# A change to a kernel

A Trainium2 kernel in raw Bass. Each change is traced through the code before it is run; then its result is given, and at the end why.

## The inputs

From the reference program:

~~~python
D_MODEL = 1024
BATCH = 1
SEQ = 1024
DEPTH = 2
CHUNK = 64
N_MIXERS = 2
N_SB_LAYERS = (DEPTH + 1) // 2
N_CV_LAYERS = DEPTH // 2
SB_HEADS = 16
SB_HEAD_DIM = D_MODEL // SB_HEADS
Q_BLOCK = 128
CONV_WIDTH = 31
N_EXPERTS = 16
N_GROUPS = 4
EXPERTS_PER_GROUP = N_EXPERTS // N_GROUPS
TOP_K = 2
D_EXPERT = 512
EXPERT_BLOCK = 256
NORM_EPS = 1e-6
kernel_name = "hybrid_stickbreak_conformer_groupmoe"
_drawn_inputs = setup_inputs
def setup_inputs(seed: int = 0) -> dict:
    key = jax.random.key(seed)
    ks = jax.random.split(key, 24)
    D, F, E = D_MODEL, D_EXPERT, N_EXPERTS
    nrm = lambda k, shape, s: jax.random.normal(k, shape, jnp.float32) * s
    return {
        "x": nrm(ks[0], (BATCH, SEQ, D), 1.0),
        "c": nrm(ks[1], (BATCH, D), 1.0),
        "norm1_g": 1.0 + nrm(ks[2], (DEPTH, D), 0.02),
        "norm2_g": 1.0 + nrm(ks[3], (DEPTH, D), 0.02),
        "w_ada": nrm(ks[4], (DEPTH, D, 6 * D), 0.5 * D ** -0.5),
        "b_ada": nrm(ks[5], (DEPTH, 6 * D), 0.02),
        "sb_w_qkv": nrm(ks[6], (N_SB_LAYERS, D, 3 * D), D ** -0.5),
        "sb_w_o": nrm(ks[7], (N_SB_LAYERS, D, D), D ** -0.5),
        "cv_w_in": nrm(ks[8], (N_CV_LAYERS, D, 2 * D), D ** -0.5),
        "cv_b_in": nrm(ks[9], (N_CV_LAYERS, 2 * D), 0.02),
        "cv_w_dw": nrm(ks[10], (N_CV_LAYERS, CONV_WIDTH, D), CONV_WIDTH ** -0.5),
        "cv_b_dw": nrm(ks[11], (N_CV_LAYERS, D), 0.02),
        "cv_ln_g": 1.0 + nrm(ks[12], (N_CV_LAYERS, D), 0.02),
        "cv_ln_b": nrm(ks[13], (N_CV_LAYERS, D), 0.02),
        "cv_w_out": nrm(ks[14], (N_CV_LAYERS, D, D), D ** -0.5),
        "cv_b_out": nrm(ks[15], (N_CV_LAYERS, D), 0.02),
        "w_router": nrm(ks[16], (D, E), D ** -0.5),
        "b_router": nrm(ks[17], (E,), 0.01),
        "moe_w_gate": nrm(ks[18], (DEPTH, E, D, F), D ** -0.5),
        "moe_w_up": nrm(ks[19], (DEPTH, E, D, F), D ** -0.5),
        "moe_w_down": nrm(ks[20], (DEPTH, E, F, D), F ** -0.5),
        "final_g": 1.0 + nrm(ks[21], (D,), 0.02),
    }
def setup_inputs(seed=0):
    import zlib
    import numpy as np
    out = dict(_drawn_inputs(seed))
    spreads = {}
    factors = {'cv_b_in': 4.233,
     'cv_b_dw': 3.283,
     'cv_ln_g': 3.633,
     'cv_ln_b': 4.353,
     'cv_b_out': 3.555,
     'final_g': 2.75}
    for name, (base, spread) in spreads.items():
        noise = np.random.default_rng([zlib.crc32(name.encode()), seed]).standard_normal(out[name].shape)
        drawn = base * np.exp(spread * noise) if base else spread * noise
        out[name] = __import__('jax').numpy.asarray(drawn.astype(out[name].dtype))
    for name, factor in factors.items():
        out[name] = (out[name] * factor).astype(out[name].dtype)
    return out
~~~

## The kernel

This version passes the check below. Parts that the changes do not touch are left out, as marked.

~~~python
from contextlib import ExitStack
import concourse.bass as bass
from concourse import mybir
P = 128
T, D, F, E = 1024, 1024, 512, 16
HEADS, HD = 16, 64
TT, DC = T // P, D // P
GROUPS, EPG = 4, 4
CW = 31
EPS = 1e-6
PIECE = DC * 512
ADA = 12
# ... lines 13 to 17 left out
QUARTERS = P // UNIT
# ... lines 19 to 22 left out
QUARTER = D // QUARTERS
FIRST = 5
TILES = (FIRST, TT - FIRST)
WIDTH = (P * FIRST, T - P * FIRST)
TAPS = 4
TAP_SETS = 8
SUMMED = [(0, 3), (1, 0), (1, 1), (1, 2), (1, 3)]
# ... lines 30 to 38 left out
def trunk(nc, x, c_col, b_ada, final_g, vec_cols, b_out, b_router, w_router, w_ada, w_qkv, w_o, w_in, w_out,
# ... lines 40 to 47 left out
    with ctx:
# ... lines 49 to 56 left out
        bcA, bcB, bcC = sb("bcA", [P, D]), sb("bcB", [P, D]), sb("bcC", [P, D])
        pbuf = sb("pbuf", [P, 2, D + 2])
        oT = sb("oT", [P, DC, P])
        ident, ones, upper = sb("ident", [P, P]), sb("ones", [P, P]), sb("upper", [P, P])
# ... lines 61 to 69 left out
        ss, rstd = sb("ss", [P, TT]), sb("rstd", [P, TT])
# ... lines 71 to 73 left out
        wts = sb("wts", [P, 2, TT])
# ... lines 75 to 79 left out
        ln_var, ln_rstd, ln_shift = (sb(f"ln_{k}", [P, TT]) for k in ("var", "rstd", "shift"))
# ... lines 81 to 86 left out
        hbuf = [pbuf[:, 0, 0:D], pbuf[:, 1, 0:D], bcA[:, :], bcB[:, :]]
        def hrow(n, t):
            return kv[:, D * t:D * (t + 1)] if n == 1 else hbuf[t % 4]
# ... lines 90 to 110 left out
        tap_sums = [bcB[:, 0:WIDTH[0]], pflat[:, 1648:1648 + WIDTH[1]]] + [late_sums[:, b, :] for b in range(3)]
        w_tap = iota_i[:, :].bitcast(f32)
        fold = maskb[:, :].bitcast(f32)[:, 0:32]
        o_ += 2 * WIDTH[0]
        cv = kv[:, o_:o_ + 2 * WIDTH[0]].rearrange("p (b t) -> p b t", b=2)
        y_new = kv[:, o_:o_ + D]
        scT = oT[:, 0:2, :]
        hflat = hT[:, :, :].rearrange("p c t -> p (c t)")
        xg = [hflat[:, QUARTER * u:QUARTER * (u + 1)] for u in range(2)]
        xs = hflat[:, 768:768 + QUARTER]
        xs_c = xs.rearrange("p (c t) -> p c t", c=DC)
        xT = hflat[:, 512:768].rearrange("p (c t) -> p c t", c=DC)
        sg, ha, haT = hflat[:, 1024:1152], hflat[:, 1152:1280], hflat[:, 1280:1408]
        yo = [hflat[:, 1792 + QUARTER * u:1792 + QUARTER * (u + 1)] for u in range(2)]
        spare = kv[:, 3 * PIECE:4 * PIECE]
        wset = [[ring[:, 0, :], ring[:, 1, :]], [kv[:, 0:PIECE], kv[:, PIECE:2 * PIECE]],
                [hflat[:, DC * P * 4:DC * P * 8], spare]]
        wdown = [[ring[:, 2, D * f:D * (f + 1)] for f in range(QUARTERS)],
                 [kv[:, 2 * PIECE + D * f:2 * PIECE + D * (f + 1)] for f in range(QUARTERS)],
# ... lines 130 to 136 stand in the diff
        high_hot = hots[:, 6 * TT * UNIT:6 * TT * UNIT + 2 * TT * TABLE].rearrange("p (n b) -> p n b", b=TABLE)
        def tmp(n, w=E):
            return spare[:, n * P:n * P + TT * w].rearrange("p (t e) -> p t e", t=TT)
        route_both, route_run, reset = (
            spare[:, n * P:n * P + E * (TT + 1)].rearrange("p (e t) -> p e t", t=TT + 1) for n in (24, 26, 28))
        ps = ctx.enter_context(nc.psum_tensor("ps", [P, 8 * 512], f32))
        def bank(b, n=1):
            return ps[:, 512 * b:512 * (b + n)]
        const_made, quarters_made = sem("const_made"), sem("quarters_made")
        tiles_moved, cols_loaded = [sem(f"tiles_moved{b}") for b in range(4)], sem("cols_loaded")
        x_loaded, last_loaded, out_stored = tiles_moved[0:2], tiles_moved[2:4], tiles_moved
        cond_made = sem("cond_made")
        zeros_made = sem("zeros_made")
        ada_loaded = [sem(f"ada_loaded{u}") for u in range(2)]
        first_cols_loaded, chunk_made = sem("first_cols_loaded"), sem("chunk_made")
        bias_loaded = [sem(f"bias_loaded{u}") for u in range(2)]
        row_stored = [sem(f"row_stored{u}") for u in range(2)]
        ada_used, ada_row, row_turned = sem("ada_used"), sem("ada_row"), sem("row_turned")
# ... lines 155 to 159 left out
        sq_done, h_made, h_turned, h_kept, h_kept2 = (sem("sq_done"), sem("h_made"), sem("h_turned"), sem("h_kept"),
                                                      sem("h_kept2"))
# ... lines 162 to 172 left out
        conv_turned, conv_kept, diag_made, taps_summed, taps_kept = (
            sem("conv_turned"), sem("conv_kept"), sem("diag_made"), sem("taps_summed"), sem("taps_kept"))
# ... lines 175 to 178 left out
        out_done, out_kept, out_read, out_used = sem("out_done"), sem("out_kept"), sem("out_read"), sem("out_used")
# ... lines 180 to 184 left out
        w_loaded = [[sem(f"w_loaded{s}{k}") for k in range(3)] for s in range(3)]
        warmed, idx_made, idx_next = sem("warmed"), both("idx_made"), both("idx_next")
        x_gathered = [[sem(f"x_gathered{l}{u}") for u in range(2)] for l in range(2)]
        x_turned, x_scaled, xT_kept = both("x_turned"), both("x_scaled"), both("xT_kept")
        up_done, silu_done, ha_made, haT_kept = both("up_done"), both("silu_done"), both("ha_made"), both("haT_kept")
        down_done, y_kept = both("down_done"), both("y_kept")
        stored = both("stored")
        y_gathered = [sem(f"y_gathered{b}") for b in range(4)]
        x_added, rows_stored = both("x_added"), both("rows_stored")
        y_stored = [[sem(f"y_stored{l}{u}") for u in range(2)] for l in range(2)]
        dve_step, g_loaded = sem("dve_step"), sem("g_loaded")
        final_made, lower_landed = sem("final_made"), [sem(f"lower_landed{b}") for b in range(2)]
        block = ctx.enter_context(nc.Block())
        MOD = [(0, 0, 1, 2), (0, 3, 4, 5), (1, 0, 1, 2), (1, 3, 4, 5), (0, 3, 4, 5), (1, 3, 4, 5)]
        def set_of(e):
            return e % 3 if e < E - 1 else 1
        def pieces_before(l, e):
            return l * sum(set_of(o) == set_of(e) for o in range(E)) + sum(set_of(o) == set_of(e) for o in range(e))
# ... lines 203 to 208 stand in the diff
            return sum(turn_chunks(h // HEADS) for h in range(g))
        def z_of(p, u):
            qb = p // DC
            return bank(2 * u + p % 2) if qb < TT // 2 else bank(2 * u, 2)
        def wo_bank(qb, half):
            return bank(7) if qb < TT - 1 else bank(2 + half)
        def turn_bank(n, t):
            if n == 1:
                return 4 * (t % 2)
            return (2, 4, 2, 4, 2, 0, 2, 0)[t] if n == 3 else (0, 2, 0, 2, 4, 2, 4, 2)[t] if n == 0 else 0 if t >= FIRST else 2 * (t % 2)
        def logits_bank(l, half):
            return 4 + half if l else 7 - half
        def turned_there(n, t):
            return max([k for k in range(t) if turn_bank(n, k) == turn_bank(n, t)], default=-1)
        def gates_bank(i):
            return (4, 6, 2)[2 * i % 3]
        def values_bank(i):
            return (4, 6, 2)[(2 * i + 1) % 3]
# ... lines 227 to 238 left out
        def shifted(n, q):
            w = WIDTH[SUMMED[n][0]] + TAPS * (TAP_SETS - 1)
# ... lines 241 to 252 left out
        def mod_quarter(l, j, q):
            at = (6 * l + j) * D + QUARTER * q
            return mod_dram[at:at + QUARTER].rearrange("(c r) -> r c", r=UNIT)
        def mod_col(l, j):
            return mod_dram[(6 * l + j) * D:(6 * l + j + 1) * D].rearrange("(c p) -> p c", p=P)
        def xtile(t):
            return xq[:, t, :, :].rearrange("p c j -> p (c j)")
        @block.sync
        def _(sp):
# ... lines 262 to 264 left out
            def load_x(h):
                tiles = slice(TT // 2 * h, TT // 2 * (h + 1))
# ... lines 267 to 272 left out
            for b in range(2):
                cs = slice(PIECE // 2 * b, PIECE // 2 * (b + 1))
                sp.dma_start(ada_first[3][:, cs], w_ada[3][:, cs]).then_inc(last_loaded[b], 16)
# ... lines 276 to 302 left out
            def load_down(s, src):
                for f in range(QUARTERS):
                    sp.dma_start(wdown[s][f], src[:, D * f:D * (f + 1)]).then_inc(w_loaded[s][2], 16)
# ... lines 306 to 310 left out
            def experts(l):
                if l:
# ... lines 313 to 317 left out
                    sp.wait_ge(x_turned[l], 1)
                    first_expert(l, 2, 1)
                else:
                    sp.wait_ge(x_turned[l], 1)
# ... lines 322 to 351 left out
            def load_shifted(n):
                h, c = SUMMED[n]
# ... lines 354 to 356 left out
                if n == 2:
                    sp.wait_ge(conv_turned, TURNED.index(SUMMED[0]) + 1)
# ... lines 359 to 382 left out
            sp.wait_ge(out_done, 2 * TT)
# ... lines 384 to 390 left out
            sp.dma_start(final_gain, final_g.partition_broadcast(P)).then_inc(g_loaded, 16)
            for t in range(TT):
                sp.wait_ge(final_made, t + 1)
                sp.dma_start(out[t * P:(t + 1) * P, :], hbuf[t % 4]).then_inc(out_stored[t % 4], 16)
# ... lines 395 to 397 left out
        def _(pool):
            nc.gpsimd.memset(ident[:, :], 0.0)
# ... lines 400 to 408 left out
            nc.gpsimd.affine_select(out=ident[:, :], in_=ident[:, :], compare_op=ALU.not_equal, fill=1.0, base=0,
# ... lines 410 to 427 left out
            def load_modc(n):
                l, shift, scale, gate = MOD[n]
                with nc.allow_non_contiguous_dma("a vector by its chunks, to columns"):
                    for k, j in enumerate((shift, scale)):
# ... lines 432 to 437 left out
            def load_gate(l, j):
                pool.dma_start(bcC[:, :], mod_row(l, j)).then_inc(gate_loaded, 16)
            def load_gate_quarters(l, j):
                for q in range(QUARTERS):
                    at = (6 * l + j) * D + QUARTER * q
                    pool.dma_start(bcC[UNIT * q:UNIT * (q + 1), 0:QUARTER],
                                   mod_dram[at:at + QUARTER].partition_broadcast(UNIT)).then_inc(gate_loaded, 16)
# ... lines 445 to 478 left out
            def moe(l):
# ... lines 480 to 498 left out
                with pool.Fori(0, before) as i:
                    for u in range(2):
                        pool.wait_ge(x_turned[l], 2 * i + u + 1)
# ... lines 502 to 511 left out
                for t in range(TT):
                    pool.indirect_dma_start(
                        out=y_lower[t], out_offset=None, in_=y_dram[l],
                        in_offset=bass.IndirectOffsetOnAxis(ap=dest[:, 0, t:t + 1], axis=0)).then_inc(lower_landed[t // 4], 16)
                pool.wait_ge(rows_stored[l], 1)
                for t in range(TT):
                    if t >= 4:
                        pool.wait_ge(x_added[l], t - 3)
                    pool.indirect_dma_start(
                        out=y_upper[t % 4], out_offset=None, in_=y_dram[l],
                        in_offset=bass.IndirectOffsetOnAxis(ap=dest[:, 1, t:t + 1], axis=0)).then_inc(y_gathered[t % 4], 16)
# ... lines 523 to 530 left out
            def make_taps(n):
                c = SUMMED[n][1]
                shape = [P, QUARTERS * TAP_SETS, 32]
                nc.gpsimd.tensor_tensor(tap_set.rearrange("p (s m) -> p s m", m=32),
                                        fold.unsqueeze(1).to_broadcast(shape),
                                        w_tap[:, 32 * c:32 * c + 32].unsqueeze(2).to_broadcast(shape),
                                        ALU.mult).then_inc(diag_made, 1)
            pool.wait_ge(cols_loaded, 64)
            pool.wait_ge(diag_made, 1)
            pool.wait_ge(h_made, 3 * TT)
            make_taps(0)
            for n in range(1, len(SUMMED)):
                pool.wait_ge(taps_summed, n)
                make_taps(n)
            pool.wait_ge(values_done, 2 * DC)
            pool.dma_start(b_gated, b_out.partition_broadcast(P)).then_inc(bc_loaded, 16)
            for t in range(TT):
                store_h(3, t)
            pool.wait_ge(out_used, TT)
            load_gate_quarters(1, 5)
            moe(1)
        @block.scalar
        def _(act):
            act.wait_ge(cols_loaded, 48)
# ... lines 555 to 566 stand in the diff
                nc.scalar.activation(rstd[:, t:t + tiles], ss[:, t:t + tiles], ACT.Sqrt, bias=eps[:, :],
                                     scale=1.0 / D).then_inc(root_done, tiles)
            def norm_keep(n, t):
                act.wait_ge(h_turned, TT * n + t + 1)
                for c in range(4):
                    ins = nc.scalar.activation(hT[:, c, t * P:(t + 1) * P],
                                               bank(turn_bank(n, t))[:, c * P:(c + 1) * P], ACT.Identity,
                                               bias=modc[:, n, 0, c:c + 1], scale=modc[:, n, 1, c:c + 1])
                ins.then_inc(h_kept, 1)
            def keep_scores(l, half):
                act.wait_ge(logits_done[l], half + 1)
                nc.scalar.activation(scT[:, half, :], bank(logits_bank(l, half))[:, 0:P], ACT.Sigmoid).then_inc(scT_made[l], 1)
            def keep_rows(g):
                if g >= 2:
                    act.wait_ge(row_stored[g % 2], 64 * (g // 2))
                act.wait_ge(ada_reduced, g + 1)
                nc.scalar.activation(ada_out[:, g % 2, :], bank(4 + g % 2), ACT.Copy).then_inc(row_kept, 1)
            act.wait_ge(const_made, 2)
            for h in range(2):
                act.wait_ge(x_loaded[h], 16)
                for t in range(TT // 2 * h, TT // 2 * (h + 1)):
                    square(0, t)
                roots(0, TT // 2 * h, TT // 2)
                for t in range(TT // 2 * h, TT // 2 * (h + 1)):
# ... lines 591 to 593 left out
                    else:
                        act.wait_ge(h_turned, t + 1)
                        nc.scalar.activation(hT[:, 0:4, t * P:(t + 1) * P],
                                             bank(turn_bank(0, t)).rearrange("p (c j) -> p c j", c=4), ACT.Copy
                                             ).then_inc(h_kept, 1)
            kept = 0
            for cc in range(16):
# ... lines 601 to 605 left out
                if cc < 8:
                    nc.scalar.activation(xq[:, :, cc, :], src.rearrange("p (t j) -> p t j", t=TT),
                                         ACT.Copy).then_inc(proj_kept, 1)
                else:
                    nc.scalar.activation(kT[:, cc - 8, :], src, ACT.Copy).then_inc(proj_kept, 1)
# ... lines 611 to 614 left out
            for t in range(TT):
                act.wait_ge(proj_done, 16 + 2 * (t + 1))
                nc.scalar.activation(vt[:, t, :], bank(qk_bank(t), 2), ACT.Copy).then_inc(proj_kept, 1)
            def omegas(p, u):
# ... lines 619 to 622 left out
                nc.scalar.activation(omega[:, u, 0:w], z_of(p, u)[:, 0:w], ACT.Sigmoid,
                                     scale=-HD ** -0.5).then_inc(omega_done, 1)
            def betas(p, u):
# ... lines 626 to 628 left out
                nc.scalar.activation(beta[:, u, 0:w], z_of(p, u)[:, 0:w], ACT.Sigmoid,
                                     scale=HD ** -0.5).then_inc(sig_done, 1)
            def keep_turned(p, u):
# ... lines 632 to 635 left out
                for k in range(turn_chunks(qb)):
# ... lines 637 to 639 left out
                    nc.scalar.activation(probT[p % 2][:, u, n0:n1], bank(4 + n % 2)[:, 0:n1 - n0],
                                         ACT.Copy).then_inc(probT_kept, 1)
            def keep_outputs(group):
# ... lines 643 to 646 left out
                nc.scalar.activation(oTs[qb % 2][:, 4 * half:4 * half + 4, :],
                                     bank(6).rearrange("p (c t) -> p c t", c=4), ACT.Copy).then_inc(oT_kept, 1)
            for p in range(PAIRS + 1):
# ... lines 650 to 662 left out
                    keep_outputs((p - 2) // 4)
                if p >= 19 and (p - 19) % DC == 0:
                    act.wait_ge(x_made, 2 * ((p - 19) // DC) + 2)
                    square(1, (p - 19) // DC)
            act.wait_ge(x_made, 2 * (TT - 1))
            square(1, TT - 2)
            roots(1, TT - 2)
            keep_outputs(2 * TT - 1)
            def moe(l):
                keep_scores(l, 1)
                def silu(b):
                    act.wait_ge(up_done[l], b + 1)
                    nc.scalar.activation(sg, bank(0)[:, 0:P], ACT.Silu).then_inc(silu_done[l], 1)
                def store(b, half):
                    act.wait_ge(y_kept[l], b + 2)
                    for q in range(QUARTERS):
                        act.dma_start(y_dram[l][ds(b * UNIT, UNIT), QUARTER * q:QUARTER * (q + 1)],
                                      yo[half][UNIT * q:UNIT * (q + 1), :]
# ... lines 681 to 686 stand in the diff
                with act.Fori(1, pairs) as i:
                    for u in range(2):
                        silu(2 * i + u)
                        store(2 * i + u - 1, 1 - u)
                store(2 * pairs - 1, 1)
                nc.scalar.activation(table_ahead[:, l:l + 1], eps[:, :], ACT.Sqrt)
                for u in range(2):
                    act.wait_ge(x_gathered[l][u], 16 * pairs)
                    act.wait_ge(y_stored[l][u], 16 * QUARTERS * pairs)
                nc.scalar.activation(ss[:, 0:1], eps[:, :], ACT.Copy).then_inc(rows_stored[l], 1)
            act.wait_ge(modc_made, 4)
            for t in range(4):
                norm_keep(1, t)
            act.wait_ge(x_made, 2 * TT)
            square(1, TT - 1)
            roots(1, TT - 1)
            norm_keep(1, 4)
            nc.scalar.activation(table_ahead[:, 3:4], eps[:, :], ACT.Sigmoid)
# ... lines 705 to 709 left out
            def gate(i):
# ... lines 711 to 714 left out
                if i == 0:
                    for t0, t1 in FIRST_PARTS:
                        at = 512 * gates_bank(0) + first_column(t0)
                        ins = nc.scalar.activation(usig[:, 0, P * t0:P * t1], ps[:, at:at + P * (t1 - t0)], ACT.Sigmoid,
# ... lines 719 to 723 left out
            for t in range(TT + 2):
                if t < TT:
                    act.wait_ge(x_added[0], t + 1)
                    square(2, t)
# ... lines 728 to 734 left out
            def keep_chunk(n):
                h, c = TURNED[n]
                act.wait_ge(conv_turned, n + 1)
                nc.scalar.activation(xt[h][:, :, c * P:(c + 1) * P],
                                     bank(0, 2)[:, 0:WIDTH[h]].rearrange("p (t j) -> p t j", j=P),
                                     ACT.Copy).then_inc(conv_kept, 1)
            def keep_taps(n):
                h, c = SUMMED[n]
# ... lines 743 to 747 left out
            def normalise(g):
                h = g // FIRST
                row = xt[h][:, g - FIRST * h, :]
                nc.scalar.activation(row, row, ACT.Identity, scale=ln_rstd[:, g:g + 1],
                                     bias=ln_shift[:, g:g + 1]).then_inc(normed, 1)
            def activate(g):
                for c in range(DC):
                    if c % 4 == 0:
                        act.wait_ge(turned_back, 2 * g + c // 4 + 1)
                    ins = nc.scalar.activation(hT[:, c, g * P:(g + 1) * P],
                                               bank(back_bank(g) + c // 4)[:, c % 4 * P:(c % 4 + 1) * P], ACT.Silu,
                                               bias=ln_b_c[:, c:c + 1], scale=ln_g_c[:, c:c + 1])
                ins.then_inc(ln_done, 1)
            def keep_out(n):
                act.wait_ge(out_done, n + 1)
                nc.scalar.activation(xt[0][:, n // 2, 512 * (n % 2):512 * (n % 2) + 512], out_bank(n // 2, n % 2),
                                     ACT.Copy).then_inc(out_kept, 1)
# ... lines 765 to 812 left out
            def late_square(t):
                act.wait_ge(out_used, t + 1)
                square(3, t)
# ... lines 816 to 819 left out
            late_square(3)
            roots(3, 2, 2)
            late_square(4)
            roots(3, 4)
            activate(FIRST + 2)
            norm_keep(3, 0)
            late_square(5)
            roots(3, 5)
            norm_keep(3, 1)
            norm_keep(3, 2)
            late_square(6)
            roots(3, 6)
            norm_keep(3, 3)
            norm_keep(3, 4)
            late_square(7)
            roots(3, 7)
            norm_keep(3, 5)
            keep_scores(1, 0)
            norm_keep(3, 6)
# ... lines 839 to 846 stand in the diff
            steps = [0]
            def step(ins):
                steps[0] += 1
                ins.then_inc(dve_step, 1)
                dve.wait_ge(dve_step, steps[0])
            V = nc.vector
            for n, dst in enumerate((tokid[:, :], pref_g[:, :, :].rearrange("p t g -> p (t g)"),
                                     pref_e[:, :, :].rearrange("p t e -> p (t e)"))):
                dve.wait_ge(const_made, 3 + n)
                step(V.tensor_copy(dst, iota_i[:, 0:dst.shape[1]]))
            V.tensor_scalar(tile_first[:, :], tokid[:, :], tokid[:, 0:1], None, ALU.subtract)
            def norm_scale(n, t):
                dve.wait_ge(root_done, TT * n + t + 1)
                step(V.reciprocal(rstd[:, t:t + 1], rstd[:, t:t + 1]))
# ... lines 861 to 867 stand in the diff
                    dve.wait_ge(h_turned, TT * n + t - 3)
                    if n == 3:
                        dve.wait_ge(h_stored[t % 4], 16 * (TT // 4 + t // 4))
                V.tensor_scalar(hrow(n, t), xtile(t), rstd[:, t:t + 1], None, ALU.mult).then_inc(h_made, 1)
            def norm_keep(n, t):
                dve.wait_ge(h_turned, TT * n + t + 1)
                for c in range(4, DC):
                    ins = V.tensor_scalar(hT[:, c, t * P:(t + 1) * P], bank(turn_bank(n, t) + 1)[:, (c - 4) * P:(c - 3) * P],
                                          modc[:, n, 1, c:c + 1], modc[:, n, 0, c:c + 1], ALU.mult, ALU.add)
                ins.then_inc(h_kept2, 1)
            def make_modc(n):
                gain = norm_c[:, DC * n:DC * (n + 1)] if n < 4 else norm_quarters[:, DC * (n - 4):DC * (n - 3)]
                V.scalar_tensor_tensor(modc[:, n, 1, :], modc[:, n, 1, :], 1.0, gain,
                                       ALU.add, ALU.mult).then_inc(modc_made, 1)
            for t in range(4):
                norm_scale(0, t)
            dve.wait_ge(cols_loaded, 48)
            step(V.tensor_scalar(b_ada_c[:, DC:2 * DC], b_ada_c[:, DC:2 * DC], 1.0, None, ALU.add))
            def keep_raw(t):
# ... lines 887 to 940 left out
            def add_projection(qb, half):
                n, cs = 2 * qb + half, slice(512 * half, 512 * half + 512)
# ... lines 943 to 946 left out
                V.tensor_tensor(xt, wo_bank(qb, half), bcC[:, cs], ALU.mult).then_inc(wo_scaled, 1)
                dve.wait_ge(wo_scaled, n + 1)
                V.tensor_tensor(xt, xt, bcB[:, cs], ALU.add).then_inc(x_made, 1)
# ... lines 950 to 973 left out
            def moe(l):
                sc, sel, rank, best = (tmp(n) for n in range(4))
                beats = spare[:, 4 * P:7 * P].rearrange("p (n j s) -> p n j s", j=EPG, s=EPG - 1)
                chosen = spare[:, 7 * P:9 * P].rearrange("p (k t e) -> p k t e", k=2, t=TT)
                gs, same, group = (tmp(n, GROUPS) for n in (10, 11, 12))
                top = tmp(13, 1)
                padded, ends, zero = (spare[:, (16 + n) * P:(16 + n) * P + E] for n in range(3))
                first_row = tmp(19)
                products = spare[:, 20 * P:22 * P].rearrange("p (k t e) -> p k t e", k=2, t=TT)
# ... lines 983 to 1045 left out
                summed = mark(V.tensor_reduce(wts[:, :, :], products, AX.X, ALU.add))
# ... lines 1047 to 1053 left out
                step(V.tensor_copy(dest[:, :, :], wts[:, :, :]))
# ... lines 1055 to 1080 left out
                step(V.tensor_reduce(wts[:, :, :], products, AX.X, ALU.add))
                total = top.rearrange("p t e -> p (t e)")
                step(V.tensor_tensor(total, wts[:, 0, :], wts[:, 1, :], ALU.add))
                step(V.reciprocal(total, total))
                step(V.tensor_tensor(wts[:, :, :], wts[:, :, :], total.unsqueeze(1).to_broadcast([P, 2, TT]), ALU.mult))
                rows, straight, turned_round = (spare[:, (20 + n) * P:(20 + n) * P + 2 * TT].rearrange(
                    "p (k t) -> p k t", k=2) for n in range(3))
                swap, stay = (spare[:, (24 + n) * P:(24 + n) * P + TT] for n in range(2))
# ... lines 1089 to 1094 left out
                for k in range(2):
                    ins = V.tensor_tensor(turned_round[:, k, :], wts[:, 1 - k, :], swap, ALU.mult)
                step(ins)
                step(V.tensor_tensor(wts[:, :, :], wts[:, :, :], stay.unsqueeze(1).to_broadcast([P, 2, TT]), ALU.mult))
                step(V.tensor_tensor(wts[:, :, :], wts[:, :, :], turned_round, ALU.add))
                moved, scaled = (modc[:, 4 + l, k, :].unsqueeze(2).to_broadcast([P, DC, UNIT]) for k in range(2))
                def scale_rows(b, u, gathers, first=False):
# ... lines 1102 to 1104 left out
                    V.transpose(xs, xg[u]).then_inc(x_turned[l], 1)
                    dve.wait_ge(x_turned[l], b + 1)
# ... lines 1107 to 1116 left out
                def keep_y(b, half):
                    dve.wait_ge(down_done[l], b + 1)
                    V.tensor_tensor(yo[half], bank(6)[:, 0:QUARTER],
                                    bcC[:, 0:QUARTER], ALU.mult).then_inc(y_kept[l], 1)
# ... lines 1121 to 1145 left out
                        keep_y(2 * j + u + 3, 1 - u)
                        turn_ha(2 * j + u + 4)
                        scale_rows(2 * j + u + 6, u, j + 4)
                before = dve.value_load(bounds[0:1, E + 2:E + 3], min_val=MINBLK * E // 2 - 1, max_val=MAXBLK // 2)
                two_before = dve.value_load(bounds[0:1, E + 3:E + 4], min_val=MINBLK * E // 2 - 2, max_val=MAXBLK // 2)
                for u in range(2):
                    if not u:
                        dve.wait_ge(up_done[l], 2 * before + 1)
                        move_rows(2 * before + 1)
                    dve.wait_ge(haT_kept[l], 2 * before + u)
                    gated_half(2 * before + u)
                    dve.wait_ge(y_stored[l][1 - u], 16 * QUARTERS * (before if u else two_before))
                    keep_y(2 * two_before + 1 + u, 1 - u)
                    turn_ha(2 * before + u)
                dve.wait_ge(y_stored[l][1], 16 * QUARTERS * before)
                keep_y(2 * pairs - 1, 1)
            def combine(l, t):
                dve.wait_ge(y_gathered[t % 4], 16 * (TT // 4 * l + t // 4 + 1))
# ... lines 1164 to 1170 stand in the diff
                step(ins)
            norm_keep(1, 4)
            norm_scale(1, TT - 1)
            norm_keep(1, 5)
            norm_keep(1, 6)
            dve.wait_ge(const_made, 6)
            V.tensor_copy(lane[:, :], iota_i[:, :])
            norm_keep(1, 7)
            moe(0)
            add_lower(0)
            for t in range(TT + 2):
                if t < TT:
                    combine(0, t)
                if 1 <= t <= TT:
                    norm_scale(2, t - 1)
                if 2 <= t < FIRST + 3:
                    norm_keep(2, t - 2)
            V.memset(u_all[:, :, 0:CW - 1], 0.0)
            V.tensor_reduce(fold, ident[:, :].rearrange("p (j m) -> p m j", j=TAPS), AX.X, ALU.add).then_inc(diag_made, 1)
            def gated(i):
# ... lines 1191 to 1193 left out
                at = CW - 1 + WIDTH[0] * h
                if i == 0:
                    for t0, t1 in FIRST_PARTS:
                        src = 512 * values_bank(0) + first_column(t0)
                        ins = V.scalar_tensor_tensor(u_all[:, 0, at + P * t0:at + P * t1], ps[:, src:src + P * (t1 - t0)],
# ... lines 1199 to 1201 left out
                V.scalar_tensor_tensor(in_parts(h, u_all[:, c, at:at + WIDTH[h]]), parts(h, values_bank(i)),
                                       b_in_c[:, c:c + 1], in_parts(h, usig[:, i % 2, 0:WIDTH[h]]), ALU.add,
                                       ALU.mult).then_inc(u_done, 1)
            def statistics(g):
                h = g // FIRST
                row = xt[h][:, g - FIRST * h, :]
                dve.wait_ge(conv_kept, DC * (h + 1))
                for j in range(2):
                    ins = V.bn_stats(bn_part[:, j, :], row[:, 512 * j:512 * j + 512])
# ... lines 1211 to 1242 left out
            def add_output(t):
                y = xt[0][:, t, :] if t < FIRST else y_new
                if t < FIRST:
                    dve.wait_ge(out_kept, 2 * t + 2)
                    step(V.tensor_tensor(y, y, bcC[:, :], ALU.mult))
                else:
                    for half in range(2):
                        n, cs = 2 * t + half, slice(512 * half, 512 * half + 512)
                        dve.wait_ge(out_done, n + 1)
                        V.tensor_tensor(y[:, cs], out_bank(t, half), bcC[:, cs], ALU.mult).then_inc(out_read, 1)
# ... lines 1253 to 1255 left out
                V.tensor_tensor(xtile(t), xtile(t), y, ALU.add).then_inc(out_used, 1)
            def add_bias(t):
                step(V.tensor_tensor(xtile(t), xtile(t), b_gated, ALU.add))
            dve.wait_ge(gate_loaded, 96)
            dve.wait_ge(bc_loaded, 16)
            step(V.tensor_tensor(b_gated, b_gated, bcC[:, :], ALU.mult))
# ... lines 1262 to 1273 left out
            V.tensor_tensor(xtile(TT - 1), xtile(TT - 1), b_gated, ALU.add).then_inc(x_biased, 1)
            add_output(4)
            for t in range(4):
                norm_scale(3, t)
            add_output(5)
            norm_keep(3, 0)
            norm_scale(3, 4)
            norm_keep(3, 1)
            norm_scale(3, 5)
            add_output(6)
            norm_keep(3, 2)
            norm_scale(3, 6)
            norm_keep(3, 3)
            norm_keep(3, 4)
            add_output(7)
            norm_keep(3, 5)
            norm_scale(3, 7)
            norm_keep(3, 6)
            norm_keep(3, 7)
            moe(1)
            add_lower(1)
# ... lines 1295 to 1301 stand in the diff
        @block.tensor
        def _(pe):
            mm = nc.tensor.matmul
            pe.wait_ge(cond_made, 2)
            def modulation(n):
                if n < 3:
                    pe.wait_ge(at_loaded[(n + 2) % 3], 16)
                for c in range(DC):
                    q = c % QUARTERS
                    if n == 3 and c % 4 == 0:
                        pe.wait_ge(last_loaded[c // 4], 16)
                    ins = mm(bank(4 + n)[32 * q:32 * q + 32, :], cond_wide[:, c, :],
                             ada_first[n][:, 512 * c:512 * c + 512],
                             start=(c < QUARTERS), stop=(c >= QUARTERS), skip_group_check=True)
                ins.then_inc(ada_used, 1)
            def turn_modulation(n):
                pe.wait_ge(ada_row, n + 1)
                for c in range(4 * n, 4 * n + 4):
                    ins = mm(bank(4)[:, c:c + 1], kv[:, c * P:(c + 1) * P], ones[:, 0:1], start=True, stop=True)
                if n == FIRST_ADA - 1:
                    ins.then_inc(row_turned, 1)
            def turn(n, t):
# ... lines 1324 to 1326 left out
                for c in range(DC):
                    ins = nc.tensor.transpose(bank(turn_bank(n, t), 2)[:, c * P:(c + 1) * P],
                                              hrow(n, t)[:, c * P:(c + 1) * P], ident[:, :])
# ... lines 1330 to 1333 left out
            def logits(n, half):
# ... lines 1335 to 1337 left out
                for c in range(DC):
                    for g, t in enumerate(tiles):
                        ins = mm(bank(logits_bank(n // 2, half))[32 * g:32 * g + 32, 0:P], wr[:, c, :], hT[:, c, t * P:(t + 1) * P],
                                 start=(c == 0), stop=(c == DC - 1), skip_group_check=True)
                ins.then_inc(logits_done[n // 2], 1)
            def project_rows(cc, half, chunks):
                j, q = cc // 4, cc % 4
                for c in chunks:
                    if half == 0 and cc == 0:
                        pe.wait_ge(chunk_made, c + 1)
                    ins = mm(bank(qk_bank(cc) + half), ring[:, j % 3, D * q + P * c:D * q + P * c + P],
# ... lines 1349 to 1374 left out
            for cc in range(16):
# ... lines 1376 to 1384 left out
                while reduced < reduced_after(cc):
# ... lines 1386 to 1388 left out
                    for k in range(4):
                        ins = mm(bank(4 + reduced % 2)[32 * k:32 * k + 32, :], ones[:, 0:32], ada_sum[k], start=True,
# ... lines 1391 to 1393 left out
            for t in range(TT):
# ... lines 1395 to 1398 left out
                for half in range(2):
                    for c in range(DC):
                        ins = mm(bank(qk_bank(t) + half), hT[:, c, t * P:(t + 1) * P],
                                 ring[:, (4 + half) % 3, 512 * c:512 * c + 512], start=(c == 0), stop=(c == DC - 1))
                    ins.then_inc(proj_done, 1)
            def scores(p):
# ... lines 1405 to 1409 left out
                for n0 in range(0, w, 512):
                    n1 = min(w, n0 + 512)
                    for u in range(2):
                        mm(z_of(p, u)[:, n0:n1], xq[HD * u:HD * u + HD, qb, c, :], kT[HD * u:HD * u + HD, c, n0:n1],
                           start=True, stop=n1 < w)
                for u in range(2):
                    mm(z_of(p, u)[:, w - P:w], identb[:, :], maskb[:, :], start=False, stop=True).then_inc(z_done, 1)
            def turn_probabilities(p, u):
                qb, g = p // DC, 2 * p + u
                pe.wait_ge(prob_made, g + 1)
                for k in range(turn_chunks(qb)):
# ... lines 1421 to 1423 left out
                    for s in range(4 * k, min(qb + 1, 4 * k + 4)):
                        ins = nc.tensor.transpose(bank(4 + n % 2)[:, (s - 4 * k) * P:(s - 4 * k + 1) * P],
                                                  prob[:, u, s * P:(s + 1) * P], ident[:, :])
                    ins.then_inc(prob_turned, 1)
            def values(p):
# ... lines 1429 to 1432 left out
                for s in range(qb + 1):
                    for u in range(2):
                        at = c * P + HD * u
                        ins = mm(bank(6)[HD * u:HD * u + HD, (c % 4) * P:(c % 4 + 1) * P], vt[:, s, at:at + HD],
# ... lines 1437 to 1439 left out
            def project(qb, half, chunks):
                for c in chunks:
# ... lines 1442 to 1451 left out
                    ins = mm(wo_bank(qb, half), oTs[qb % 2][:, c, :], ring[:, half, 512 * c:512 * c + 512],
# ... lines 1453 to 1478 left out
            def moe(l):
                pe.wait_ge(scT_made[l], 2)
                for half in range(2):
                    ins = nc.tensor.transpose(bank(6)[:, P * half:P * half + P], scT[:, half, :], ident[:, :])
                ins.then_inc(score_done[l], 1)
                pe.wait_ge(picked[l], 1)
                mm(bank(5)[:, P:P + E], ones[:, :], route_run[:, :, TT], start=True, stop=True)
                mm(bank(5)[:, 0:P], upper[:, :], route_both[:, :, 1:].rearrange("p e t -> p t e"), start=True, stop=False)
                mm(bank(5)[:, 0:P], ones[:, :], route_run[:, :, 0:TT].rearrange("p e t -> p t e"), start=False,
# ... lines 1488 to 1493 left out
                for k, low in enumerate((low_row, low_tile)):
                    pe.wait_ge(hot_made[l], k + 1)
                    for n in range(2 * TT):
                        for q in range(QUARTERS):
                            ins = mm(bank(6)[UNIT * q:UNIT * (q + 1), 0:TABLE], low[:, n, :], high_hot[:, n, :],
# ... lines 1499 to 1502 left out
                def gate_up(b, s, first_unit=False):
# ... lines 1504 to 1506 left out
                    for c in range(DC):
                        for q in range(QUARTERS):
                            ins = mm(bank(0)[UNIT * q:UNIT * (q + 1), 0:2 * P], xT[:, c, :],
# ... lines 1510 to 1512 left out
                def down(b, s):
                    pe.wait_ge(haT_kept[l], b + 1)
                    pe.wait_ge(y_kept[l], b + 1)
                    for f in range(QUARTERS):
                        for q in range(QUARTERS):
                            ins = mm(bank(6)[UNIT * q:UNIT * (q + 1), 0:QUARTER], haT[:, UNIT * f:UNIT * (f + 1)],
                                     wdown[s][f][:, QUARTER * q:QUARTER * (q + 1)],
# ... lines 1520 to 1543 left out
            def first_input(t, part):
# ... lines 1545 to 1547 left out
                for k in range(DC):
                    ins = mm(to, ring[:, part, 512 * k:512 * k + P], hT[:, k, t * P:(t + 1) * P],
# ... lines 1550 to 1552 left out
            def gated_input(i, part):
# ... lines 1554 to 1558 left out
                for b in range(2 - h):
                    at = WIDTH[0] * h + w * b
                    for k in range(DC):
                        ins = mm(bank((gates_bank, values_bank)[part](i) + b)[:, 0:w],
                                 ring[:, j % 3, 512 * k + P * (c % 4):512 * k + P * (c % 4) + P],
                                 hT[:, k, at:at + w], start=(k == 0), stop=(k == DC - 1))
                ins.then_inc((gates_done, values_done)[part], 1)
            def turn_chunk(n):
                h, c = TURNED[n]
                if (h, c) in SUMMED:
                    pe.wait_ge(taps_kept, SUMMED.index((h, c)) + 1)
                    src = tap_sums[SUMMED.index((h, c))]
# ... lines 1571 to 1578 left out
                for t in range(TILES[h]):
                    ins = nc.tensor.transpose(bank(0, 2)[:, t * P:(t + 1) * P], src[:, t * P:(t + 1) * P], ident[:, :])
                ins.then_inc(conv_turned, 1)
            def sum_taps(n):
                h, c = SUMMED[n]
                w = WIDTH[h] // (2 - h)
                pe.wait_ge(shift_loaded[n and 1 - n % 2], 16 * TAPS * QUARTERS * (1, 2, 1, 3, 2)[n])
                pe.wait_ge(diag_made, n + 2)
# ... lines 1587 to 1592 left out
                for i in range(TAP_SETS):
                    rows = 32 * min(TAPS, CW - TAPS * i)
                    for b in range(2 - h):
                        for q in range(QUARTERS):
                            ins = mm(bank(sums_bank(n) + b)[32 * q:32 * q + 32, 0:w],
# ... lines 1598 to 1601 left out
            def turn_back(g):
# ... lines 1603 to 1610 left out
                for c in range(DC):
                    ins = nc.tensor.transpose(bank(back_bank(g) + c // 4)[:, c % 4 * P:(c % 4 + 1) * P],
                                              xt[h][:, g - FIRST * h, c * P:(c + 1) * P], ident[:, :])
                    if c % 4 == 3:
                        ins.then_inc(turned_back, 1)
            def project_out(t, half):
                n = 2 * t + half
                if n < 2:
                    if half:
                        pe.wait_ge(taps_kept, len(SUMMED))
# ... lines 1621 to 1628 left out
                for c in range(DC):
                    ins = mm(out_bank(t, half), hT[:, c, t * P:(t + 1) * P],
                             ring[:, (8 + half) % 3, 512 * c:512 * c + 512], start=(c == 0), stop=(c == DC - 1))
                ins.then_inc(out_done, 1)
# ... lines 1633 to 1675 left out
            project_out(4, 1)
            turn_back(6)
            project_out(5, 0)
            turn_back(7)
            project_out(5, 1)
            pe.wait_ge(out_kept, 2 * FIRST)
            turn(3, 0)
            project_out(6, 0)
            turn(3, 1)
            project_out(6, 1)
            turn(3, 2)
            project_out(7, 0)
            turn(3, 3)
            turn(3, 4)
            project_out(7, 1)
            turn(3, 5)
            logits(3, 0)
            turn(3, 6)
# ... lines 1694 to 1699 stand in the diff
    from concourse.bass_utils import run_bass_kernel_spmd
    a = {k: np.asarray(v) for k, v in inputs.items()}
    def pieces(w, k, order=None):
        w = w.reshape(-1, k, P, w.shape[-1] // 512, 512).transpose(0, 3, 2, 1, 4)
        w = w.reshape(-1, P, k * 512)
        return np.ascontiguousarray(w if order is None else w[order])
    def by_columns(w):
        qk = w[:4].reshape(4, P, DC, 4, P).transpose(0, 1, 3, 2, 4).reshape(4, P, DC * 512)
        return np.concatenate([qk, w[4:]])
    def col(v):
        return v.reshape(-1, P).T
    def quarter_col(v):
        return v.reshape(QUARTERS, DC, UNIT).transpose(0, 2, 1).reshape(P, DC)
    def rows(w, k):
        return np.ascontiguousarray(w.reshape(-1, k, P, w.shape[-1]).transpose(0, 2, 1, 3)).reshape(-1, P, k * w.shape[-1])
    def gate_up(gate, up):
        halves = [v.reshape(-1, QUARTERS, DC, UNIT, 2, 2, P).transpose(0, 2, 1, 3, 4, 5, 6).reshape(-1, DC, P, 2, 2, P)
                  for v in (gate, up)]
# ... lines 1718 to 1753 left out
~~~

## The check

Each version is built for the chip and then run in the instruction-level simulator with its race detector on. The run must end, and the outputs must be finite and agree with the reference within bounds. A version can fail by a data race, a semaphore race, a deadlock, NaN or inf, wrong values, a read of memory that it has not written, or a refusal by the build. The simulator fills memory that was never written with NaN and refuses most reads of bytes that still belong to an earlier tile.

## Change 1, to the kernel above

~~~diff
--- before.py
+++ after.py
@@ -130,7 +130,7 @@
                  [bcA[:, :], bcB[:, :], oT[:, :, :].rearrange("p c t -> p (c t)"), pbuf[:, 0, 0:D]]]
         final_gain = ring[:, 2, 0:D]
         y_upper = [kv[:, D * b:D * (b + 1)] for b in range(4)]
-        y_lower = [spare[:, D * t:D * (t + 1)] for t in range(4)] + wdown[2]
+        y_lower = wdown[2] + [spare[:, D * t:D * (t + 1)] for t in range(4)]
         hots = hflat[:, 2304:2304 + TT * (3 * UNIT + TABLE)].bitcast(mybir.dt.bfloat16)
         low_hot, low_row, low_tile = (
             hots[:, 2 * TT * UNIT * k:2 * TT * UNIT * (k + 1)].rearrange("p (n s) -> p n s", s=UNIT) for k in range(3))
@@ -203,6 +203,12 @@
         def qk_bank(n):
             return 0 if n % 2 else 6
         PAIRS = TT * DC
+        SUMMED_TILES = range(FIRST, TT)
+        def tile_sum(t):
+            return bank(2 * (t - FIRST), 2)
+        def choice_diag(k, t):
+            at = QUARTER + P * (2 * (t - FIRST) + k)
+            return bcC[:, at:at + P]
         def turn_chunks(qb):
             return 1 if qb < TT // 2 else 2
         def chunks_before(g):
@@ -555,12 +561,12 @@
             nc.scalar.activation(cond[:, :], ccol, ACT.Silu).then_inc(cond_made, 1)
             act.wait_ge(const_made, 1)
             nc.scalar.activation(cond_wide[:, :, 0], ccol, ACT.Silu).then_inc(cond_made, 1)
-            def square(n, t):
+            def square(n, t, row=None):
                 if n == 1:
                     spare_row = ring[:, 2, 3 * D:4 * D] if t < TT - 1 else bcB[:, :]
                 else:
                     spare_row = oT[:, :, :].rearrange("p c t -> p (c t)")
-                nc.scalar.activation(spare_row, xtile(t), ACT.Square,
+                nc.scalar.activation(spare_row, xtile(t) if row is None else row, ACT.Square,
                                      accum_out=ss[:, t:t + 1]).then_inc(sq_done, 1)
                 act.wait_ge(sq_done, TT * n + t + 1)
             def roots(n, t, tiles=1):
@@ -681,6 +687,12 @@
                                       ).then_inc(y_stored[l][half], 16)
                 act.wait_ge(bounds_made[l], 1)
                 pairs = act.value_load(bounds[0:1, E + 1:E + 2], min_val=MINBLK * E // 2, max_val=MAXBLK // 2)
+                if l:
+                    act.wait_ge(x_turned[l], 1)
+                    for t in SUMMED_TILES:
+                        for k in range(2):
+                            ins = nc.scalar.activation(choice_diag(k, t), ident[:, :], ACT.Copy, scale=wts[:, k, t:t + 1])
+                    ins.then_inc(diag_made, 1)
                 silu(0)
                 silu(1)
                 store(0, 0)
@@ -839,8 +851,12 @@
             norm_keep(3, 7)
             moe(1)
             for t in range(TT):
-                act.wait_ge(x_added[1], t + 1)
-                square(4, t)
+                if t in SUMMED_TILES:
+                    act.wait_ge(out_done, 2 * TT + t - FIRST + 1)
+                    square(4, t, tile_sum(t))
+                else:
+                    act.wait_ge(x_added[1], t + 1)
+                    square(4, t)
                 roots(4, t)
         @block.vector
         def _(dve):
@@ -861,7 +877,10 @@
                 if n == 4:
                     if t >= 4:
                         dve.wait_ge(out_stored[t % 4], 16 * (1 + t // 4))
-                    V.scalar_tensor_tensor(hbuf[t % 4], xtile(t), rstd[:, t:t + 1], final_gain, ALU.mult,
+                    if t in SUMMED_TILES:
+                        dve.wait_ge(out_done, 2 * TT + t - FIRST + 1)
+                    V.scalar_tensor_tensor(hbuf[t % 4], tile_sum(t) if t in SUMMED_TILES else xtile(t), rstd[:, t:t + 1],
+                                           final_gain, ALU.mult,
                                            ALU.mult).then_inc(final_made, 1)
                     return
                 if t >= 4 and n != 1:
@@ -1164,7 +1183,7 @@
                 V.scalar_tensor_tensor(xtile(t), y_upper[t % 4], wts[:, 1, t:t + 1], xtile(t), ALU.mult,
                                        ALU.add).then_inc(x_added[l], 1)
             def add_lower(l):
-                for t in range(TT):
+                for t in range(FIRST if l else TT):
                     if t % 4 == 0:
                         dve.wait_ge(lower_landed[t // 4], 64 * (l + 1))
                     ins = V.scalar_tensor_tensor(xtile(t), y_lower[t], wts[:, 0, t:t + 1], xtile(t), ALU.mult, ALU.add)
@@ -1295,7 +1314,7 @@
             for t in range(TT + 1):
                 if t == 1:
                     dve.wait_ge(g_loaded, 16)
-                if t < TT:
+                if t < FIRST:
                     combine(1, t)
                 if t:
                     norm_scale(4, t - 1)
@@ -1694,6 +1713,19 @@
             turn(3, 7)
             logits(3, 1)
             moe(1)
+            pe.wait_ge(diag_made, len(SUMMED) + 2)
+            pe.wait_ge(lower_landed[1], 128)
+            for t in SUMMED_TILES:
+                for half in range(2):
+                    cs = slice(512 * half, 512 * half + 512)
+                    mm(tile_sum(t)[:, cs], ident[:, :], xtile(t)[:, cs], start=True, stop=False)
+                    mm(tile_sum(t)[:, cs], choice_diag(0, t), y_lower[t][:, cs], start=False, stop=False)
+            for t in SUMMED_TILES:
+                pe.wait_ge(y_gathered[t % 4], 16 * TT // 2)
+                for half in range(2):
+                    cs = slice(512 * half, 512 * half + 512)
+                    ins = mm(tile_sum(t)[:, cs], choice_diag(1, t), y_upper[t % 4][:, cs], start=False, stop=True)
+                ins.then_inc(out_done, 1)
 def kernel(**inputs):
     import numpy as np
     import concourse.bacc as bacc
~~~

### Trace

1. Hunks in diff order.
 - `y_lower` swaps its halves. Tiles 0–3 become `bcA`, `bcB`, `oT`, `pbuf[:,0,0:D]`, and tiles 4–7 become `spare` rows.
 - New names: `SUMMED_TILES` = 5, 6, 7; `tile_sum(t)` = bank pairs 0–1, 2–3, 4–5; `choice_diag(k,t)` = pieces of `bcC`.
 - `square` gains `row`.
 - ACT `moe(1)` gains an `x_turned[1]` wait, six Copy activations and one `diag_made` increment.
 - ACT's final loop reads PSUM for tiles 5–7 after `out_done`.
 - DVE `norm_scale(4,t)` does the same.
 - `add_lower(1)` and `combine(1,·)` shrink to tiles 0–4.
 - PE gains matmuls after `moe(1)`, waits on `diag_made`, `lower_landed[1]`, `y_gathered`, and three `out_done` increments.

2. `y_lower` swap, tiles and lifetimes. Could a buffer be overwritten before its reader?
 - `square(4,t)` dumps into `oT`, now `y_lower[2]`. Its reader is DVE in `add_lower(1)`, which ends in `step(ins)` before `combine(1,0)`. ACT waits `x_added[1] >= 1`, so the dump comes later.
 - `hbuf[0]`, `hbuf[2]`, `hbuf[3]` are `y_lower[3]`, `y_lower[0]`, `y_lower[1]`. DVE itself writes them in `norm_scale(4,·)` after that step.
 - PE's tiles 5–7 are `spare[1024:4096]`, which neither `hbuf` nor the dump touches.
 - In layer 0, `add_lower(0)` still reads all eight before any `x_added[0]`.

3. Gather side of the swap. Pool issues the eight lower gathers in one loop with no wait between iterations, so whatever precedes them covers both halves. Those waits are left out. The set of destination bytes is the same as before; only the order inside the loop changes. `lower_landed[t // 4]` still counts four gathers per layer: 4·16·2 = 128. `add_lower(1)` waits at t=0 on index 0 and at t=4 on index 1, each for 128. PE waits `lower_landed[1] >= 128`, which is the full count for tiles 4–7.

4. `choice_diag` bounds. `QUARTER` is D/4 = 256 with `UNIT` 32. First piece: 256+0 = 256..384. Middle (t=6,k=1): 256+128·3 = 640..768. Last (t=7,k=1): 256+128·5 = 896..1024. `bcC` has D = 1024 columns, so the last piece ends exactly at its edge. `load_gate_quarters(1,5)` and `keep_y` use only columns 0..256, which are disjoint.

5. In layer 1, the earlier readers of `bcC[:,256:1024]` are `add_output` products and the `b_gated` product on DVE. ACT writes after `x_turned[1] >= 1`, which DVE increments in `scale_rows`, long after `add_output(7)`. The last reader has an `out_read` increment or a `step`, and the normalisation of tile 7 plus the router depend on it. The write after read is ordered.

6. Are the weights final when ACT reads `wts[:,k,t:t+1]`? The printed last update is `step(V.tensor_tensor(wts..., turned_round, ALU.add))`, placed before `scale_rows` is even defined. Thus `x_turned[1]=1` implies final weights. Layer 0's weights cannot be picked up, because the semaphore is the layer-1 one. The operand is `[P,1]`; ScalarE allows a per-partition pointer scale. The Trainium skill's ScalarE page has copy in every table set, so the loaded set serves it. `ident` is fully written and has been read by the transposes.

7. Could the new ACT wait deadlock? `silu(0)` already waits `up_done[1] >= 1`, which needs the first `xT`, hence the first transpose. The new wait sits between `bounds_made` and `silu(0)`. The first transpose needs the gather, and SP waits on the same increment. Only ACT work after `x_turned` is delayed, and ACT would wait for nothing earlier that it produces itself.

8. `diag_made` count: 1 from DVE's `fold`, 5 from `make_taps`, 1 from ACT = 7. PE waits `len(SUMMED)+2` = 7. Older PE waits peak at n=4: 6. Could ACT's increment satisfy one of those? It follows `x_turned[1]`, which descends from `logits(3,1)`, later in PE program order than `sum_taps`. No.

9. PSUM reuse. Who may still read banks 0–5?
 - Bank 0: `sg` and the gated half. PE's last `down` waits `haT_kept[1]`, and `haT` follows `ha`, made from both bank-0 halves; `sg` itself needs `silu_done`.
 - Bank 5: routing sums are consumed before the dispatch tables.
 - Banks 4/5: logits are read by `keep_scores` before `scT_made[1]`, on which PE waits.
 - Banks 2/3: turns and output are consumed before `logits(3,1)`.
 - The final `keep_y` may still read bank 6, which `tile_sum` does not reach.

10. PE accumulation. Each half is one bank of 512 fp32: tile 7's second half is bank 5. `start=True` comes only on the `ident` product; the two later ones add. Other tiles' starts hit other banks, so the PSUM page's rule that the first matmul clears only its own bank's bits keeps the partial sums. Result: x + w0·lower + w1·upper, since `diag.T = diag`. Operands are fp32 in SBUF.

11. Other PE inputs. `xtile(5..7)` is finished by `add_output` before `h_made` for layer-norm 3, which PE waited on. `add_lower(1)` now touches only tiles 0–4, so nothing writes under PE.

12. Upper gathers: t=5 waits `x_added[1] >= 2`, t=7 waits 4. `combine(1,·)` reaches 5, so Pool does not starve. `y_gathered[1]` gets t=1,5 in both layers: 4·16 = 64 = `16 * TT // 2`. Slots 2 and 3 count alike. No later gather overwrites slots 1–3.

13. Does some left-out line need `x_added[1]` above 5? ACT's printed loop no longer asks for it; the unprinted lines cannot be judged.

14. `out_done`: PE gave 16 through `project_out`; the new ones are 17, 18, 19. ACT and DVE wait `2*TT + t - FIRST + 1` = 17, 18, 19. Each increment follows the last half, and matmuls complete in order, so both halves and both banks are done.

15. Readers of the sums. ACT squares tile t, `roots` raises `root_done`, and DVE waits 32+t+1 before reading the same banks. While DVE reads banks 0–1, ACT may read 2–3 and PE may write 4–5, all distinct. DVE's operation has one PSUM tensor; `rstd` and `final_gain` are in SBUF. `sq_done` still rises once per tile, and the `out_stored` waits for reused `hbuf` slots remain.

16. Forecast: a pass. The riskiest new access is PE's write into banks 0–5 straight after `moe(1)`, closed by `pe.wait_ge(haT_kept[l], b + 1)`. Next is ACT's use of `bcC` columns 256 and up, closed by `act.wait_ge(x_turned[l], 1)`. Residual doubt lies in left-out waits and the build's view of Copy with a pointer scale.

Verdict before the run: it passes the check (chance of passing: 87 in 100).

### Result

The version passed the check. It also gave the right result on a Trainium2 chip.

## Why change 1 passed

A near version failed with a data race:

~~~text
RaceCondition: Single-core race (core 0)
WRITE(oT) without proper synchronization with prior op READ(oT) which is PE instruction #10596, but this WRITE is only synchronized with PE instructions through #10590.
Prior Instruction I-14977 :  PE Matmult out=[dt.float32@ps_set+1024:[[4096, 128], [1, 512]]] in=[dt.float32@oT_set:[[1024, 128], [1, 512]], dt.float32@bcC_set+512:[[1024, 128], [1, 128]]] start_tensor_calc=False stop_tensor_calc=False tile_size=(128, 128) tile_position=(0, 0) 
[cut]
~~~

From that version to this one:

~~~diff
--- before.py
+++ after.py
@@ -131,5 +131,5 @@
         final_gain = ring[:, 2, 0:D]
         y_upper = [kv[:, D * b:D * (b + 1)] for b in range(4)]
-        y_lower = [spare[:, D * t:D * (t + 1)] for t in range(4)] + wdown[2]
+        y_lower = wdown[2] + [spare[:, D * t:D * (t + 1)] for t in range(4)]
         hots = hflat[:, 2304:2304 + TT * (3 * UNIT + TABLE)].bitcast(mybir.dt.bfloat16)
         low_hot, low_row, low_tile = (
~~~

The easiest place to break is the row that ACT uses as scratch. `square(4, t, ...)` writes its unwanted output to `oT` for every tile, and `oT` is also `wdown[2][2]`, a landing row for a lower gather. `y_lower = wdown[2] + [spare...]` makes it `y_lower[2]`. DVE alone reads that, in `add_lower(1)`, whose last instruction is closed by `step(ins)` before any `combine(1, ·)`. ACT's `act.wait_ge(x_added[1], t + 1)` then orders the first dump after that read.

In the near version `oT` was `y_lower[6]`. The message shows it: a PE matmul reads `oT` with `bcC_set+512`, which is `choice_diag(0, 6)` (256 + 128·2), into `ps_set+1024`, the first half of `tile_sum(6)`. ACT's wait on `x_added[1]` concerns DVE work and says nothing about that matmul, so the write was synchronized only through PE #10590 while the read was #10596. The writer is not named in the message; the `square` dump is the likely one.

The swap also gives PE `spare` rows for tiles 5 to 7. The old order gave it `bcB` and `pbuf[:, 0, 0:D]`, which DVE overwrites as `hbuf[3]` and `hbuf[0]`; that pair was not reported. The rule, from the code and the message: a scratch write must be ordered after every engine's read of that row.

The trace in hindsight. The forecast was right. Step 2 decided it: it found that the dump goes to `oT`, now `y_lower[2]`, and closed it by `step(ins)` and `x_added[1] >= 1`; it also placed PE's tiles in `spare[1024:4096]`. The closing step ranked PSUM reuse and `bcC` as riskier, though the near version broke on `oT`. Steps 3, 9 and 13 rested partly on left-out lines: the waits before the gathers, `out_bank` and the `gated_half` reads, and possible waits on `x_added[1]`. The simulator pass settles those orderings for the checker, and the build accepts Copy with a pointer scale. The correct chip run shows the result once, not that every ordering is safe.

To carry over. When a sum moves from one engine to another, list each buffer the new engine reads and check every later scratch or output write to those bytes, including the unused main output of an `accum_out` activation, for a wait on the new reader.
